# A change to a kernel

A Trainium2 kernel in Tile for eight cores. Each change is traced through the code before it is run; then its result is given, and at the end why.

## The reference

~~~python
import jax, jax.numpy as jnp
from jax import lax
import numpy as np
D_MODEL = 1024
BATCH = 1
SEQ = 2048
DEPTH = 1
N_MIXERS = 2
N_POOL_LAYERS = (DEPTH + N_MIXERS - 1) // N_MIXERS
N_LRU_LAYERS = DEPTH // N_MIXERS
N_META = 16
POOL_WINDOWS = (2, 4, 8, 16)
N_POOL_GROUPS = len(POOL_WINDOWS)
POOL_GROUP = D_MODEL // N_POOL_GROUPS
LRU_WIDTH = D_MODEL
LRU_HEADS = 4
LRU_HEAD_DIM = LRU_WIDTH // LRU_HEADS
LRU_C = 8.0
CONV_WIDTH = 4
CONV_LEFT = 1
N_DIRS = 2
N_EXPERTS = 16
CAPACITY_FACTOR = 2
D_EXPERT = 2048
RMS_EPS = 1e-6
kernel_name = "hybrid_pool_rglru_ec_moe_encoder"
def _rmsnorm(x, g):
    xf = x.astype(jnp.float32)
    y = xf * lax.rsqrt(jnp.mean(xf * xf, axis=-1, keepdims=True) + RMS_EPS)
    return (y * g.astype(jnp.float32)).astype(x.dtype)
def _pool_mixer(u, w, scale):
    B, T, _ = u.shape
    uf = u.astype(jnp.float32)
    cs = jnp.pad(jnp.cumsum(uf, axis=1), ((0, 0), (1, 0), (0, 0)))
    t = jnp.arange(T)
    outs = []
    for g, win in enumerate(POOL_WINDOWS):
        sl = slice(g * POOL_GROUP, (g + 1) * POOL_GROUP)
        lo = jnp.clip(t - win // 2, 0, T)
        hi = jnp.clip(t + win - win // 2, 0, T)
        cnt = (hi - lo).astype(jnp.float32)[:, None]
        csg = cs[..., sl]
        mean = (jnp.take(csg, hi, axis=1) - jnp.take(csg, lo, axis=1)) / cnt
        outs.append(mean - uf[..., sl])
    p = jnp.stack(outs, axis=2).astype(u.dtype)
    y = jnp.einsum('btgc,gcd->btgd', p, w).reshape(B, T, D_MODEL)
    return y * scale
def _lru_combine(left, right):
    a1, b1 = left
    a2, b2 = right
    return a1 * a2, a2 * b1 + b2
def _rglru_mixer(u, w_in, conv_w, conv_b, w_gates, b_gates, lam, w_out):
    B, T, _ = u.shape
    xy = jnp.einsum('btd,de->bte', u, w_in)
    xb, yb = jnp.split(xy, 2, axis=-1)
    xp = jnp.pad(xb, ((0, 0), (CONV_LEFT, CONV_WIDTH - 1 - CONV_LEFT), (0, 0)))
    xc = conv_b + sum(xp[:, k:k + T] * conv_w[k] for k in range(CONV_WIDTH))
    xh = xc.reshape(B, T, LRU_HEADS, LRU_HEAD_DIM)
    xf = xc.astype(jnp.float32)
    hs = []
    for d in range(N_DIRS):
        gl = jnp.einsum('bthi,ghij->gbthj', xh, w_gates[d]) + b_gates[d][:, None, None]
        gates = jax.nn.sigmoid(gl.astype(jnp.float32)).reshape(2, B, T, LRU_WIDTH)
        r, i = gates[0], gates[1]
        log_a = -LRU_C * r * jax.nn.softplus(-lam[d].astype(jnp.float32))
        a = jnp.exp(log_a)
        b = jnp.sqrt(-jnp.expm1(2.0 * log_a)) * (i * xf)
        _, h = lax.associative_scan(_lru_combine, (a, b), axis=1, reverse=(d == 1))
        hs.append(h)
    hsum = (hs[0] + hs[1]).astype(u.dtype)
    return jnp.einsum('bte,ed->btd', hsum * jax.nn.gelu(yb), w_out)
def _expert_choice_ffn(u, router_w, w_gate, w_up, w_down):
    B, T, D = u.shape
    cap = CAPACITY_FACTOR * T // N_EXPERTS
    logits = jnp.einsum('btd,de->bte', u, router_w).astype(jnp.float32)
    aff = jax.nn.softmax(logits, axis=-1)
    g, idx = lax.top_k(jnp.swapaxes(aff, 1, 2), cap)
    flat_idx = idx.reshape(B, N_EXPERTS * cap)
    xs = jax.vmap(lambda ub, ib: ub[ib])(u, flat_idx).reshape(B, N_EXPERTS, cap, D)
    hid = jax.nn.silu(jnp.einsum('becd,edf->becf', xs, w_gate)) * \
        jnp.einsum('becd,edf->becf', xs, w_up)
    ys = jnp.einsum('becf,efd->becd', hid, w_down) * g[..., None].astype(u.dtype)
    out = jax.vmap(lambda yb, ib: jnp.zeros((T, D), u.dtype).at[ib].add(yb))(
        ys.reshape(B, N_EXPERTS * cap, D), flat_idx)
    return out
def setup_float32(seed: int = 0) -> dict:
    key = jax.random.key(0)
    ks = jax.random.split(key, 20)
    f32 = jnp.float32
    nrm = lambda k, s: jax.random.normal(k, s, f32)
    R, H, hd = LRU_WIDTH, LRU_HEADS, LRU_HEAD_DIM
    a8 = jax.random.uniform(ks[12], (N_LRU_LAYERS, N_DIRS, R), f32, 0.9, 0.999)
    s = a8 ** (1.0 / LRU_C)
    lam = jnp.log(s) - jnp.log1p(-s)
    return {
        "x": nrm(ks[0], (BATCH, SEQ, D_MODEL)),
        "meta_tokens": nrm(ks[1], (N_META, D_MODEL)),
        "norm_mix": 1.0 + 0.02 * nrm(ks[2], (DEPTH, D_MODEL)),
        "norm_ffn": 1.0 + 0.02 * nrm(ks[3], (DEPTH, D_MODEL)),
        "norm_final": 1.0 + 0.02 * nrm(ks[4], (D_MODEL,)),
        "pool_w": nrm(ks[5], (N_POOL_LAYERS, N_POOL_GROUPS, POOL_GROUP, POOL_GROUP)) * POOL_GROUP ** -0.5,
        "pool_scale": 1.0 + 0.02 * nrm(ks[6], (N_POOL_LAYERS, D_MODEL)),
        "lru_w_in": nrm(ks[7], (N_LRU_LAYERS, D_MODEL, 2 * R)) * D_MODEL ** -0.5,
        "lru_conv_w": nrm(ks[8], (N_LRU_LAYERS, CONV_WIDTH, R)) * CONV_WIDTH ** -0.5,
        "lru_conv_b": 0.01 * nrm(ks[9], (N_LRU_LAYERS, R)),
        "lru_w_gates": nrm(ks[10], (N_LRU_LAYERS, N_DIRS, 2, H, hd, hd)) * hd ** -0.5,
        "lru_b_gates": 0.01 * nrm(ks[11], (N_LRU_LAYERS, N_DIRS, 2, H, hd)),
        "lru_lambda": lam,
        "lru_w_out": nrm(ks[13], (N_LRU_LAYERS, R, D_MODEL)) * R ** -0.5,
        "router_w": nrm(ks[14], (DEPTH, D_MODEL, N_EXPERTS)) * D_MODEL ** -0.5,
        "moe_w_gate": nrm(ks[15], (DEPTH, N_EXPERTS, D_MODEL, D_EXPERT)) * D_MODEL ** -0.5,
        "moe_w_up": nrm(ks[16], (DEPTH, N_EXPERTS, D_MODEL, D_EXPERT)) * D_MODEL ** -0.5,
        "moe_w_down": nrm(ks[17], (DEPTH, N_EXPERTS, D_EXPERT, D_MODEL)) * D_EXPERT ** -0.5,
    }
def reference_float32(x, meta_tokens, norm_mix, norm_ffn, norm_final, pool_w, pool_scale,
              lru_w_in, lru_conv_w, lru_conv_b, lru_w_gates, lru_b_gates, lru_lambda,
              lru_w_out, router_w, moe_w_gate, moe_w_up, moe_w_down):
    B = x.shape[0]
    meta = jnp.broadcast_to(meta_tokens.astype(x.dtype)[None], (B, N_META, D_MODEL))
    h = jnp.concatenate([meta, x], axis=1)
    for i in range(DEPTH):
        u = _rmsnorm(h, norm_mix[i])
        j = i // N_MIXERS
        if i % N_MIXERS == 0:
            h = h + _pool_mixer(u, pool_w[j], pool_scale[j])
        else:
            h = h + _rglru_mixer(u, lru_w_in[j], lru_conv_w[j], lru_conv_b[j],
                                 lru_w_gates[j], lru_b_gates[j], lru_lambda[j], lru_w_out[j])
        h = h + _expert_choice_ffn(_rmsnorm(h, norm_ffn[i]), router_w[i],
                                   moe_w_gate[i], moe_w_up[i], moe_w_down[i])
    h = _rmsnorm(h, norm_final)
    return h[:, N_META:]
_drawn_inputs = setup_float32
def setup_float32(seed=0):
    import zlib
    import numpy as np
    out = dict(_drawn_inputs(seed))
    spreads = {}
    factors = {'meta_tokens': 6.924,
     'norm_mix': 3.501,
     'norm_ffn': 4.969,
     'norm_final': 2.862,
     'pool_scale': 3.45}
    for name, (base, spread) in spreads.items():
        noise = np.random.default_rng([zlib.crc32(name.encode()), seed]).standard_normal(out[name].shape)
        drawn = base * np.exp(spread * noise) if base else spread * noise
        out[name] = __import__('jax').numpy.asarray(drawn.astype(out[name].dtype))
    for name, factor in factors.items():
        out[name] = (out[name] * factor).astype(out[name].dtype)
    return out
def setup_inputs():
    return {k: jnp.asarray(v).astype(jnp.bfloat16) for k, v in setup_float32(0).items()}
def reference(**inputs):
    out = reference_float32(**{k: v.astype(jnp.float32) for k, v in inputs.items()})
    return jax.tree.map(lambda v: v.astype(jnp.bfloat16), out)
~~~

## The kernel

This version passes the check below. Parts that the changes do not touch are left out, as marked.

~~~python
import numpy as np
import ml_dtypes
import concourse.bass as bass
import concourse.expressions as ex
from concourse import mybir
from concourse.replica_groups import CoreAddress, get_dma_mask_from_physical, logical_to_physical_core_id
ACT = mybir.ActivationFunctionType
ALU = mybir.AluOpType
F32, BF16, FP16, I32 = mybir.dt.float32, mybir.dt.bfloat16, mybir.dt.float16, mybir.dt.int32
AX = mybir.AxisListType
D, T, TL, CAP = 1024, 2064, 258, 258
KX = (112, 96, 96)
J0, J1 = (0, 59, 155), (120, 216, 258)
OFF = (0, 120, 277)
NB = 380
SEGS = ((0, 0, 120, True), (1, 59, 120, False), (1, 120, 216, True), (2, 155, 216, False), (2, 216, 258, True))
WINS = (2, 4, 8, 16)
GROUPS = [list(range(8))]
NPASS = 6
KEY_LO = -104.0
EPS = 1e-6
NRING, NPRE = 12, 5
NEARLY = 5
CH = (256, 256, 256, 256)
def input_shard_spec():
    c = ("core_a", "core_b", "hbm")
    return {
        "moe_w_gate": (None, c, None, None),
        "moe_w_up": (None, c, None, None),
        "moe_w_down": (None, c, None, None),
    }
def _band_table():
    tab = np.zeros((8, 112, 5, NB), np.float32)
    for r in range(8):
        s = min(max(258 * r - 24, 0), 1760)
        for k in range(3):
# ... lines 37 to 43 left out
            tab[r, :, 4, cols] = eq
            for g, w in enumerate(WINS):
                lo = np.clip(tout - w // 2, 0, T)
                hi = np.clip(tout + w - w // 2, 0, T)
                band = (tin[:, None] >= lo) & (tin[:, None] < hi)
                tab[r, :, g, cols] = band / (hi - lo).astype(np.float32)[None] - eq
    return tab.astype(ml_dtypes.bfloat16)
C_ID, C_JM, C_J1, C_TRI, C_IOTA, C_V, C_G1, C_GL, C_GW, C_J17, C_K, C_END = 0, 128, 144, 145, 231, 317, 365, 366, 383, 400, 401, 412
GRID = (-104.0, -60.0, -40.0, -28.0, -20.0, -15.0, -12.0, -10.0, -8.5, -7.2, -6.0, -5.0, -4.2, -3.5, -2.8, -2.0, -1.0, 0.5)
def _const_table():
    c = np.zeros((128, C_END), np.float32)
    c[:, C_ID:C_ID + 128] = np.eye(128)
# ... lines 56 to 74 left out
    c[:, C_K + 10] = (-j + 3) * f[5]
    return c
def kernel(tc, ins, outs):
    nc = tc.nc
    out = outs[0]
    band_d = nc.inline_tensor(_band_table().reshape(8, 112, 5 * NB), name="bandtab")
    const_d = nc.inline_tensor(_const_table(), name="consttab")
    pid = nc.sync.partition_id()
    s0 = ex.smin(ex.smax(pid * 258 - 24, 0), 1760)
    SYNC = mybir.DependencyInfo(mybir.DependencyClass.Sync, mybir.DependencyReason.DATA)
    def after(inst, *others):
        for o in others:
            tc.add_manual_dep(inst.ins, o.ins.name, SYNC, reason="order")
    NOSYNC = mybir.DependencyInfo(mybir.DependencyClass.NoSync, mybir.DependencyReason.DATA)
    def behind_of(inst, *others):
        for o in others:
            tc.add_manual_dep(inst.ins, o.ins.name, NOSYNC, reason="issue order")
    from contextlib import ExitStack
    with ExitStack() as es:
        dram = es.enter_context(tc.tile_pool(name="dram", bufs=1, space=bass.MemoryType.DRAM))
        cst = es.enter_context(tc.sbuf_pool(name="cst", bufs=1))
        wring = es.enter_context(tc.sbuf_pool(name="wring", bufs=NRING))
        sel = es.enter_context(tc.sbuf_pool(name="sel", bufs=1))
        big = es.enter_context(tc.sbuf_pool(name="big", bufs=1))
        big2 = es.enter_context(tc.sbuf_pool(name="big2", bufs=2))
        rot = es.enter_context(tc.sbuf_pool(name="rot", bufs=2))
        rot4 = es.enter_context(tc.sbuf_pool(name="rot4", bufs=4))
        psm = es.enter_context(tc.psum_pool(name="psm", bufs=4))
        pst = es.enter_context(tc.psum_pool(name="pst", bufs=2))
        pss = es.enter_context(tc.psum_pool(name="pss", bufs=2))
        def mmtile(name):
            return psm.tile([128, 512], F32, name=name, tag="mm")
        def smtile(name):
            return pss.tile([128, 512], F32, name=name, tag="sm")
        def ring(name):
            return wring.tile([128, 4128], BF16, name=name, tag="w")
        r0, r1, r2, r3, r4 = [ring(f"pre{i}") for i in range(NPRE)]
        H = r0[0:112, 0:3072].rearrange("p (k d) -> p k d", k=3)
        band = r1[0:112, 0:5 * NB].rearrange("p (g j) -> p g j", g=5)
        GS = r1[0:112, 5 * NB:9 * NB].rearrange("p (g j) -> p g j", g=4)
        h1T = r2[:, 0:2064].rearrange("p (c j) -> p c j", c=8)
        sqT = r2[:, 2064:4128].rearrange("p (c j) -> p c j", c=8)
        pT = r3[:, 0:2064].rearrange("p (c j) -> p c j", c=8)
        xT = r3[:, 2064:4128].rearrange("p (c j) -> p c j", c=8)
        scr = big.tile([128, 6144], BF16, name="scr", tag="scr")
        M1 = scr[0:86, 0:2064].rearrange("p (c m j) -> p c m j", m=86, j=2)
        def scratch(lo, parts, n):
            return scr[0:parts, lo:lo + 2 * n].bitcast(F32)
        onesb = cst.tile([128, 128], BF16, name="onesb")
        nc.vector.memset(onesb[:], 1.0)
        epst = cst.tile([128, 1], F32, name="epst")
        nc.vector.memset(epst[:], EPS)
        ssq = sel.tile([128, 3], F32, name="ssq")
        rstd = sel.tile([128, 3], F32, name="rstd")
        nc.vector.memset(ssq[:], 1024.0)
        nc.scalar.preload_act_table_set("natural_log_exp_and_others")
        g24 = cst.tile([24, 128], BF16, name="g24")
        nc.scalar.dma_start(out=H[96:112, 0, :], in_=ins["meta_tokens"][:, :])
        for k in range(3):
            nc.sync.dma_start(out=H[0:96, k, :], in_=ins["x"][0][bass.ds(s0 + 96 * k, 96), :])
        ct = cst.tile([128, C_END], F32, name="ct")
        nc.scalar.dma_start(out=ct[:], in_=const_d[:, :])
        nc.sync.dma_start(out=r1[0:112, 0:5 * NB], in_=band_d[bass.ds(pid, 1), :, :].rearrange("o p f -> (o p) f"))
        for i, nm in enumerate(("norm_mix", "norm_ffn", "pool_scale")):
            nc.gpsimd.dma_start(out=g24[8 * i:8 * i + 8, :], in_=ins[nm][0].rearrange("(k p) -> k p", p=128))
        rw = cst.tile([128, 8, 16], BF16, name="rw")
        nc.gpsimd.dma_start(out=rw[:], in_=ins["router_w"][0].rearrange("(k p) e -> p k e", p=128))
        wp = r4[:, 0:2048].rearrange("p (c d) -> p c d", c=8)
        last_load = nc.sync.dma_start(out=wp, in_=ins["pool_w"][0].rearrange("g (c p) d -> p (g c) d", p=128))
        gfb = cst.tile([128, D], BF16, name="gfb")
        nc.sync.dma_start(out=gfb[:], in_=ins["norm_final"][:].rearrange("(o d) -> o d", o=1).broadcast_to([128, D]))
        pw = mmtile("pw")
        for _ in range(54):
            nc.tensor.matmul(pw[:, 0:128], lhsT=onesb[:], rhs=onesb[:], start=True, stop=True)
        nload = [0]
        late = []
        def load_w(e):
            wg, wu, wd = [], [], []
            def one(nm, src, shape_k, lst):
                t = ring(nm)
                tv = t[:, 0:4096].rearrange("p (k f) -> p k f", k=shape_k)
                dm = nc.sync.dma_start(out=tv, in_=src)
                nload[0] += 1
                if nload[0] > NEARLY:
                    after(dm, *late)
                lst.append(tv)
            for fc in range(4):
                for nm, lst in (("moe_w_gate", wg), ("moe_w_up", wu)):
                    one(f"{nm}{e}{fc}", ins[nm][0, e].rearrange("(k p) f -> p k f", p=128)[:, :, fc * 512:(fc + 1) * 512], 8, lst)
                    yield
            for fc in range(4):
                one(f"wd{e}{fc}", ins["moe_w_down"][0, e].rearrange("(k p) d -> p k d", p=128)[:, fc * 4:(fc + 1) * 4, :], 4, wd)
                yield
            W.append((wg, wu, wd))
        W = []
        lw0 = load_w(0)
        for _ in range(NEARLY):
            next(lw0)
        junk, junk2 = r0[:, 3072:4096], r2[:, 0:1024]
        nc.scalar.activation(out=junk[0:112, :], in_=H[0:112, 0, :], func=ACT.Square, accum_out=ssq[0:112, 0:1])
        nc.vector.scalar_tensor_tensor(out=junk2[0:96, :], in0=H[0:96, 1, :], scalar=1.0, in1=H[0:96, 1, :], op0=ALU.mult, op1=ALU.mult, accum_out=ssq[0:96, 1:2])
        nc.scalar.activation(out=junk[0:96, 0:640], in_=H[0:96, 2, 0:640], func=ACT.Square, accum_out=ssq[0:96, 2:3])
        ssx = sel.tile([128, 1], F32, name="ssx")
        nc.vector.scalar_tensor_tensor(out=junk2[0:96, 0:384], in0=H[0:96, 2, 640:1024], scalar=1.0, in1=H[0:96, 2, 640:1024], op0=ALU.mult, op1=ALU.mult, accum_out=ssx[0:96, :])
        ssq_i = nc.vector.tensor_tensor(out=ssq[0:96, 2:3], in0=ssq[0:96, 2:3], in1=ssx[0:96, :], op=ALU.add)
        nc.scalar.activation(out=rstd[:], in_=ssq[:], func=ACT.Ln, scale=1.0 / D, bias=epst[:])
        nc.scalar.activation(out=rstd[:], in_=rstd[:], func=ACT.Exp, scale=-0.5)
        for k in range(3):
            cs = slice(OFF[k], OFF[k] + J1[k] - J0[k])
            nc.vector.tensor_scalar(out=GS[0:KX[k], :, cs], in0=band[0:KX[k], 0:4, cs], scalar1=rstd[0:KX[k], k:k + 1], scalar2=None, op0=ALU.mult)
        identb = cst.tile([128, 128], BF16, name="identb")
        nc.vector.tensor_copy(out=identb[:], in_=ct[:, C_ID:C_ID + 128])
        identf = ct[:, C_ID:C_ID + 128]
        gT = pst.tile([128, 24], BF16, name="gT", tag="tr")
        nc.tensor.transpose(gT[:], g24[:], identb[0:24, 0:24])
        gcol = cst.tile([128, 24], F32, name="gcol")
        after(nc.vector.tensor_copy(out=gcol[:], in_=gT[:]), ssq_i)
        rwg = cst.tile([128, 8, 17], BF16, name="rwg")
        nc.gpsimd.memset(rwg[:], 0.0)
        nc.gpsimd.tensor_tensor(out=rwg[:, :, 0:16], in0=rw[:], in1=gcol[:, 8:16].unsqueeze(2).broadcast_to([128, 8, 16]), op=ALU.mult)
        sq17 = cst.tile([128, 17], BF16, name="sq17")
        nc.gpsimd.memset(sq17[:], 0.0)
        nc.gpsimd.memset(sq17[:, 16:17], 1.0)
        jmh = cst.tile([128, 16], FP16, name="jmh")
        nc.gpsimd.tensor_copy(out=jmh[:], in_=ct[:, C_JM:C_JM + 16])
        onesh = cst.tile([128, 128], FP16, name="onesh")
        nc.gpsimd.memset(onesh[:], 1.0)
        triM = cst.tile([128, 86], BF16, name="triM")
        nc.gpsimd.tensor_copy(out=triM[:], in_=ct[:, C_TRI:C_TRI + 86])
        iotaX = cst.tile([86, 86, 2], BF16, name="iotaX")
        nc.gpsimd.tensor_copy(out=iotaX[:], in_=ct[0:86, C_IOTA:C_IOTA + 86].unsqueeze(2).broadcast_to([86, 86, 2]))
        zrow = cst.tile([128, 688], BF16, name="zrow")
        nc.gpsimd.memset(zrow[:], 0.0)
        def banded(ps, dt, rhs):
            for k, a, b, st in SEGS:
                o = OFF[k] - J0[k]
                nc.tensor.matmul(ps[:, a:b], lhsT=H[0:KX[k], k, dt * 128:(dt + 1) * 128], rhs=rhs[0:KX[k], o + a:o + b], start=st, stop=True, skip_group_check=True)
        for c in range(8):
            ps = mmtile("psx")
            banded(ps, c, band[:, 4, :])
            if c % 2:
                nc.scalar.copy(out=xT[:, c, :], in_=ps[:, 0:TL])
            else:
                nc.vector.tensor_copy(out=xT[:, c, :], in_=ps[:, 0:TL])
        for c in range(8):
            ps = mmtile("psp")
            banded(ps, c, GS[:, c // 2, :])
            if c % 2:
                nc.scalar.activation(out=pT[:, c, :], in_=ps[:, 0:TL], func=ACT.Copy, scale=gcol[:, c:c + 1])
            else:
                nc.vector.tensor_scalar(out=pT[:, c, :], in0=ps[:, 0:TL], scalar1=gcol[:, c:c + 1], scalar2=None, op0=ALU.mult)
        plT = smtile("plT")
        def logit_part(dt):
            nc.tensor.matmul(plT[0:17, 0:TL], lhsT=rwg[:, dt, :], rhs=h1T[:, dt, :], start=(dt == 0), stop=False)
            nc.tensor.matmul(plT[0:17, 0:TL], lhsT=sq17[:], rhs=sqT[:, dt, :], start=False, stop=(dt == 7))
        with tc.manual_schedule(engines={mybir.EngineType.PE}):
            for dt in range(8):
                ps = mmtile("psh")
                g = dt // 2
                for c in range(2):
                    nc.tensor.matmul(ps[:, 0:TL], lhsT=wp[:, g * 2 + c, (dt % 2) * 128:(dt % 2 + 1) * 128], rhs=pT[:, g * 2 + c, :], start=(c == 0), stop=(c == 1))
                nc.vector.scalar_tensor_tensor(out=h1T[:, dt, :], in0=ps[:, 0:TL], scalar=gcol[:, 16 + dt:17 + dt], in1=xT[:, dt, :], op0=ALU.mult, op1=ALU.add)
                nc.scalar.activation(out=sqT[:, dt, :], in_=h1T[:, dt, :], func=ACT.Square)
                if dt >= 3:
                    logit_part(dt - 3)
            for dt in range(5, 8):
                logit_part(dt)
        lgT = scratch(2064, 17, TL)
        lgT_i = nc.vector.tensor_copy(out=lgT, in_=plT[0:17, 0:TL])
        plq = smtile("plq")
        for a in range(3):
            nc.tensor.transpose(plq[0:86, a * 17:(a + 1) * 17], lgT.rearrange("e (t a) -> e a t", a=3)[:, a, :], identf[0:17, 0:17])
        lg = plq[0:86, 0:51].rearrange("p (a e) -> p a e", e=17)
        rs2 = sel.tile([86, 3], F32, name="rs2")
        nc.scalar.activation(out=rs2[:], in_=lg[:, :, 16], func=ACT.Ln, scale=1.0 / D, bias=epst[0:86, :])
        nc.scalar.activation(out=rs2[:], in_=rs2[:], func=ACT.Exp, scale=-0.5)
        mx = sel.tile([86, 3], F32, name="mx")
        nc.vector.reduce_max(mx[:], lg[:, :, 0:16], axis=AX.X)
        z = sel.tile([86, 3, 16], F32, name="z")
        nc.vector.tensor_tensor(out=z[:], in0=lg[:, :, 0:16], in1=mx[:].unsqueeze(2).broadcast_to([86, 3, 16]), op=ALU.subtract)
        nc.vector.tensor_tensor(out=z[:], in0=z[:], in1=rs2[:].unsqueeze(2).broadcast_to([86, 3, 16]), op=ALU.mult)
        ez = sel.tile([86, 3, 16], F32, name="ez")
        nc.scalar.activation(out=ez[:], in_=z[:], func=ACT.Exp)
        se = sel.tile([86, 3], F32, name="se")
        nc.vector.reduce_sum(se[:], ez[:], axis=AX.X)
        lse_i = nc.scalar.activation(out=se[:], in_=se[:], func=ACT.Ln)
        allk = []
        for i in range(2):
            krep = scratch(2580 + 768 * i, 86, 384).rearrange("p (a s j) -> p a s j", a=3, s=8)
            nc.vector.tensor_tensor(out=krep, in0=z[:].rearrange("p a (s e) -> p a s e", e=2)[:, :, :, i].unsqueeze(3).broadcast_to([86, 3, 8, 16]),
                                    in1=se[:].unsqueeze(2).unsqueeze(3).broadcast_to([86, 3, 8, 16]), op=ALU.subtract)
            pr = smtile("pr")
            for a in range(3):
                nc.tensor.transpose(pr[:, a * 86:(a + 1) * 86], krep[:, a].rearrange("p s j -> p (s j)"), identf[0:86, 0:86])
            krs = scratch(4116 + 516 * i, 128, TL)
            krs_i = nc.vector.tensor_scalar(out=krs, in0=pr[:, 0:TL], scalar1=KEY_LO, scalar2=None, op0=ALU.max)
            ak = sel.tile([128, TL], F32, name=f"allk{i}")
            with tc.collective(replica_groups=GROUPS, shared_outs=[ak[:]], sems=1) as cc:
                (rcv,) = cc.sems
                inc = cc.remote_dma_broadcast_einops(ak[:], krs, remote_sem=rcv, rearrange="R (S j) f -> S (R j) f", sizes={"j": 16})
                cc.wait_inc(rcv, inc, acquire=[ak[:]])
            allk.append(ak)
        hb = big.tile([86, 3, D], BF16, name="hb")
        ux = big.tile([86, 2, 3, D], BF16, name="ux", tag="ux")
        u2 = ux[:, 0]
        h1T3 = h1T.rearrange("p k (t a) -> p k a t", a=3)
        pth = []
        for a in range(3):
            pt = psm.tile([86, D], BF16, name="pth", tag="mm")
            for dt in range(8):
                after(nc.tensor.transpose(pt[:, dt * 128:(dt + 1) * 128], h1T3[:, dt, a, :], identb[:]), lgT_i)
            u2_i = nc.scalar.activation(out=u2[:, a, :], in_=pt[:], func=ACT.Copy, scale=rs2[:, a:a + 1])
            after(u2_i, lse_i)
            pth.append(pt)
        for a in range(3):
            behind_of(nc.scalar.copy(out=hb[:, a, :], in_=pth[a][:]), u2_i)
        ag = dram.tile([T, D], BF16, name="ag")
        with tc.collective(replica_groups=GROUPS, shared_outs=[ag[:]], sems=1) as cc:
            (rcv,) = cc.sems
            inc = cc.remote_dma_broadcast_einops(ag[:].rearrange("(q a) d -> q (a d)", a=3), u2.rearrange("p a d -> p (a d)"), remote_sem=rcv, repeat="R p f -> S (R p) f")
            cc.wait_inc(rcv, inc, acquire=[ag[:]])
        def prep(i, behind=()):
            ak = allk[i]
            pk = smtile("pk")
            for a in range(3):
                behind_of(nc.tensor.transpose(pk[0:86, a * 128:(a + 1) * 128], ak[:, a * 86:(a + 1) * 86], identf), *behind)
            kt = sel.tile([86, 8, 3], F32, name=f"kt{i}")
            behind_of(nc.vector.tensor_copy(out=kt[:].rearrange("p r a -> p a r"), in_=pk[0:86, 0:384].rearrange("p (a r j) -> p a r j", a=3, j=16)[:, :, :, 0]), *behind)
            gt = sel.tile([86, 24], F32, name=f"gt{i}")
            nc.scalar.activation(out=gt[:], in_=kt[:].rearrange("p r a -> p (r a)"), func=ACT.Exp)
            R = sel.tile([86, 24, 4, 4], BF16, name=f"R{i}")
            nc.gpsimd.memset(R[:, :, 3, :], 0.0)
            nc.gpsimd.tensor_copy(out=R[:, :, 0, 0:2], in_=ct[0:86, C_V:C_V + 48].rearrange("p (c v) -> p c v", v=2))
            nc.gpsimd.tensor_copy(out=R[:, :, 0, 2], in_=gt[:])
            nc.gpsimd.tensor_tensor(out=R[:, :, 0, 3], in0=gt[:], in1=R[:, :, 0, 2], op=ALU.subtract)
            return kt, R
        def warm(n, inst):
            wt = mmtile("wt")
            for _ in range(n):
                behind_of(nc.tensor.matmul(wt[:, 0:128], lhsT=onesb[:], rhs=onesb[:], start=True, stop=True), inst)
        def topk(i, behind=()):
            ak = allk[i]
            thr = ct[:, C_G1:C_G1 + 1]
            idx = base = K = None
            for n in range(NPASS):
                cnt = rot.tile([128, 1], F32, name="cnt")
                jk = rot.tile([128, TL], BF16, name="jk")
                first = nc.vector.tensor_scalar(out=jk[:], in0=ak[:], scalar1=thr, scalar2=None, op0=ALU.is_ge, op1=ALU.add, accum_out=cnt[:])
                if n == 0:
                    after(first, *behind)
                r16 = rot.tile([128, 16], FP16, name="r16")
                r16_i = nc.vector.tensor_tensor(out=r16[:], in0=jmh[:], in1=cnt[:].broadcast_to([128, 16]), op=ALU.mult)
                pc = smtile("pc")
                pc_i = nc.tensor.matmul(pc[:, 0:16], lhsT=onesh[:], rhs=r16[:], start=True, stop=True)
                if i == 0 and n in (1, 3):
                    prepped.append(prep(len(prepped), (pc_i,)))
                if n == 1:
                    K = sel.tile([128, 11], F32, name=f"K{i}")
                    behind_of(nc.vector.tensor_scalar(out=K[:], in0=ct[:, C_K:C_K + 11], scalar1=w0[:], scalar2=None, op0=ALU.mult), r16_i)
                if 1 <= n < NPASS - 1:
                    base = rot.tile([128, 1], F32, name="base")
                    behind_of(nc.vector.tensor_tensor(out=base[:], in0=thr, in1=K[:, 4 + n:5 + n], op=ALU.add), r16_i)
                elif n == NPASS - 1:
                    bb = sel.tile([128, 2], F32, name=f"bb{i}")
                    behind_of(nc.vector.tensor_tensor(out=bb[:], in0=K[:, 9:11], in1=thr.broadcast_to([128, 2]), op=ALU.add), r16_i)
                idx = rot.tile([128, 1], F32, name="idx")
                j16 = rot.tile([128, 17], F32, name="j16")
                nc.vector.tensor_scalar(out=j16[:, 0:16], in0=pc[:, 0:16], scalar1=CAP - 0.5, scalar2=None, op0=ALU.is_ge, op1=ALU.add, accum_out=idx[:])
                t1 = rot.tile([128, 1], F32, name="thr")
                if n == 0:
                    iot = ct[:, C_IOTA:C_IOTA + 17]
                    w0 = sel.tile([128, 1], F32, name=f"w0{i}")
                    nc.vector.scalar_tensor_tensor(out=j16[:], in0=iot, scalar=idx[:], in1=ct[:, C_GW:C_GW + 17], op0=ALU.is_equal, op1=ALU.mult, accum_out=w0[:])
                    lo = sel.tile([128, 1], F32, name=f"lo{i}")
                    nc.vector.scalar_tensor_tensor(out=j16[:], in0=iot, scalar=idx[:], in1=ct[:, C_GL:C_GL + 17], op0=ALU.is_equal, op1=ALU.mult, accum_out=lo[:])
                    nc.vector.scalar_tensor_tensor(out=t1[:], in0=ct[:, C_J17:C_J17 + 1], scalar=w0[:], in1=lo[:], op0=ALU.mult, op1=ALU.add)
                elif n < NPASS - 1:
                    nc.vector.scalar_tensor_tensor(out=t1[:], in0=idx[:], scalar=K[:, n - 1:n], in1=base[:], op0=ALU.mult, op1=ALU.add)
                thr = t1[:]
            if i == 0:
                warm(14, pc_i)
            lohi = sel.tile([128, 2], F32, name=f"lohi{i}")
            nc.vector.scalar_tensor_tensor(out=lohi[:], in0=idx[:].broadcast_to([128, 2]), scalar=K[:, NPASS - 2:NPASS - 1], in1=bb[:], op0=ALU.mult, op1=ALU.add)
            lo, hi = lohi[:, 0:1], lohi[:, 1:2]
            kt, R = prepped[i]
            mk = sel.tile([86, 16, 3], F32, name=f"mk{i}")
            nc.vector.tensor_scalar(out=mk[:, 0:8, :], in0=kt[:], scalar1=hi[0:86], scalar2=None, op0=ALU.is_ge)
            nc.vector.scalar_tensor_tensor(out=mk[:, 8:16, :], in0=kt[:], scalar=lo[0:86], in1=mk[:, 0:8, :], op0=ALU.is_ge, op1=ALU.subtract)
            rs = sel.tile([86, 16], F32, name=f"rs{i}")
            nc.vector.reduce_sum(rs[:], mk[:], axis=AX.X)
            rsb = sel.tile([86, 2, 16], BF16, name=f"rsb{i}")
            nc.vector.tensor_copy(out=rsb[:, 1, :], in_=rs[:])
            nc.vector.tensor_tensor_scan(rsb[:, 0, :], onesb[0:86, 0:16], rs[:], 0.0, ALU.mult, ALU.add)
            pp = smtile("pp")
            nc.tensor.matmul(pp[0:86, 0:16], lhsT=triM[0:86, :], rhs=rsb[:, 1, :], start=True, stop=False)
            pp_i = nc.tensor.matmul(pp[0:86, 0:16], lhsT=onesb[0:86, 0:86], rhs=rsb[:, 0, :], start=False, stop=True)
            if i == 0:
                warm(24, pp_i)
            lp = sel.tile([86, 16, 3], F32, name=f"lp{i}")
# ... lines 374 to 378 left out
            pos = sel.tile([86, 24], F32, name=f"pos{i}")
            nc.vector.scalar_tensor_tensor(out=pos[:], in0=lp[:, 0:8, :].rearrange("p r a -> p (r a)"), scalar=-1.0, in1=lp[:, 8:16, :].rearrange("p r a -> p (r a)"), op0=ALU.add, op1=ALU.add)
            qoh = sel.tile([86, 3, 24], BF16, name=f"qoh{i}")
# ... lines 382 to 384 left out
            m24 = sel.tile([86, 24], BF16, name=f"m24{i}")
# ... lines 386 to 396 left out
            xv = sel.tile([86, 3, 4], F32, name=f"xv{i}")
            xs4 = sel.tile([86, 16], F32, name=f"xs4{i}")
            nc.vector.tensor_copy(out=xs4[:], in_=px[0:86, 0:16])
            nc.vector.tensor_tensor(out=xv[:].rearrange("p q v -> p (q v)"), in0=xs4[:, 0:12], in1=xs4[:, 4:16], op=ALU.subtract)
            tki = sel.tile([86, 3], I32, name=f"tki{i}")
            tki_i = nc.vector.scalar_tensor_tensor(out=tki[:], in0=xv[:, :, 0], scalar=16.0, in1=xv[:, :, 1], op0=ALU.mult, op1=ALU.add)
            gate = sel.tile([86, 3], F32, name=f"gate{i}")
# ... lines 404 to 409 left out
        def transposed(xg, behind=()):
            xsT = rot.tile([128, 8, TL], BF16, name="xsT")
            def evict(dt, src):
                if dt % 2:
                    nc.scalar.activation(out=xsT[:, dt, :], in_=src, func=ACT.Copy, scale=gcol[:, 8 + dt:9 + dt])
                else:
                    nc.vector.tensor_scalar(out=xsT[:, dt, :], in0=src, scalar1=gcol[:, 8 + dt:9 + dt], scalar2=None, op0=ALU.mult)
            if not behind:
                pts = [psm.tile([128, 2, TL], BF16, name="pt2", tag="mm") for _ in range(4)]
# ... lines 419 to 424 left out
            for dt in range(8):
                pt = pst.tile([128, TL], BF16, name="pt", tag="tr")
# ... lines 427 to 430 left out
        dense = [dram.tile([T, w], BF16, name=f"dense{c}") for c, w in enumerate(CH)]
        zeroed = []
        def zero_dense(behind):
            for c, w in enumerate(CH):
                flat = dense[c][:].rearrange("t d -> (t d)")
                n = T * w // 128
                src = zrow[:, 0:n // 6].unsqueeze(1).broadcast_to([128, 6, n // 6])
                zi = nc.sync.dma_start(out=flat.rearrange("(p s f) -> p s f", p=128, s=6), in_=src)
                after(zi, *behind)
                zeroed.append(zi)
        acc = big.tile([86, 3, D], F32, name="acc")
        fsc = sel.tile([86, len(CH), 3], F32, name="fsc")
        scattered = {}
        def expert(i, xsT, tki, gate):
            wg, wu, wd = W[i]
            hid = big.tile([128, 16, TL], BF16, name="hid")
            for f in range(16):
# ... lines 448 to 453 left out
                sg = rot.tile([128, TL], F32, name="sg")
# ... lines 455 to 459 left out
            if i == 1:
                rvs.extend([big2.tile([86, 8, 768], BF16, name="rv"), big2.tile([86, 8, 768], BF16, name="rv"),
                            big.tile([86, 8, 768], BF16, name="rvx", tag="ux"), big.tile([86, 8, 768], BF16, name="rvs", tag="scr")])
                ccx = xstack.enter_context(tc.collective(replica_groups=GROUPS, shared_outs=[t[:] for t in rvs], sems=4))
            def finish_block():
                ysT, ys, dl, c, w, d0 = pending.pop(0)
                pt = pst.tile([128, 3, 128], BF16, name="ptb", tag="tr")
                for q in range(3):
                    nc.tensor.transpose(pt[0:86, q, :], ysT[:, q * 86:(q + 1) * 86], identb[:])
                nc.vector.tensor_tensor(out=ys[:, :, dl * 128:(dl + 1) * 128], in0=pt[0:86], in1=gate[:].unsqueeze(2).broadcast_to([86, 3, 128]), op=ALU.mult)
                if (dl + 1) * 128 == w:
                    chunk_out(i, c, w, d0, ys, tki, ccx)
            for c, w in enumerate(CH):
                ys = rot4.tile([86, 3, w], BF16, name="ys")
                for dl in range(w // 128):
                    dt = d0 // 128 + dl
                    py = mmtile("py")
                    for f in range(16):
                        nc.tensor.matmul(py[:, 0:TL], lhsT=wd[f // 4][:, f % 4, dt * 128:(dt + 1) * 128], rhs=hid[:, f, :], start=(f == 0), stop=(f == 15))
                    ysT = rot.tile([128, TL], BF16, name="ysT")
# ... lines 480 to 485 left out
            xstack.close()
        def chunk_out(i, c, w, d0, ys, tki, ccx):
                dn = dense[c]
                mine = []
# ... lines 490 to 502 left out
                after(ccx.last_trigger, *mine)
                ccx.wait_inc(ccx.sems[c], inc, acquire=[rvs[c][:]])
                tails.append((c, w, d0, rvs[c]))
                sends.append(ccx.last_trigger)
        tails, sends, rvs = [], [], []
        def combine(c, w, d0, rv):
# ... lines 509 to 526 left out
                jf = rot.tile([86, 256], BF16, name="jf")
# ... lines 528 to 539 left out
        for _ in lw0:
# ... lines 541 to 543 left out
        xg1, tki1, gate1, _, gi1 = topk(1, behind=(marks[0],))
        late += gi1
        zero_dense(gi1)
        for _ in load_w(1):
            pass
        for _ in range(15):
# ... lines 550 to 557 left out
        fs = sel.tile([86, 3], F32, name="fs")
# ... lines 559 to 569 left out
        with tc.collective(replica_groups=GROUPS, shared_outs=fa, sems=6) as cc:
            for arm in tc.SwitchCoreId([mybir.EngineType.Pool], n=128):
# ... lines 572 to 577 left out
                if rank == 0:
# ... lines 579 to 582 left out
                    for n in range(6):
                        cc.wait_inc(cc.sems[n], total, acquire=[fa[n]])
        with tc.If(pid == 0):
            for n, (a, h) in enumerate(pieces):
# ... lines 587 to 592 left out
~~~

## The check

Each version is built for the chip and then run in the instruction-level simulator with its race detector on. The run must end, and the outputs must be finite and agree with the reference within bounds. A version can fail by a data race, a semaphore race, a deadlock, NaN or inf, wrong values, a read of memory that it has not written, or a refusal by the build. The simulator fills memory that was never written with NaN and refuses most reads of bytes that still belong to an earlier tile. Tile gives a tile its slot at its first write; tiles of one tag take their slots in the order in which the code first writes them, while other ready work may be reordered; a deadlock over slots is found when the kernel is built.

## Change 1, to the kernel above

~~~diff
--- before.py
+++ after.py
@@ -20,7 +20,7 @@
 KEY_LO = -104.0
 EPS = 1e-6
 NRING, NPRE = 12, 5
-NEARLY = 5
+NEARLY = 3
 CH = (256, 256, 256, 256)
 def input_shard_spec():
     c = ("core_a", "core_b", "hbm")
@@ -106,6 +106,8 @@
             return psm.tile([128, 512], F32, name=name, tag="mm")
         def smtile(name):
             return pss.tile([128, 512], F32, name=name, tag="sm")
+        def trtile(name):
+            return pst.tile([128, 512], F32, name=name, tag="tr")
         def ring(name):
             return wring.tile([128, 4128], BF16, name=name, tag="w")
         r0, r1, r2, r3, r4 = [ring(f"pre{i}") for i in range(NPRE)]
@@ -115,7 +117,7 @@
         h1T = r2[:, 0:2064].rearrange("p (c j) -> p c j", c=8)
         sqT = r2[:, 2064:4128].rearrange("p (c j) -> p c j", c=8)
         pT = r3[:, 0:2064].rearrange("p (c j) -> p c j", c=8)
-        xT = r3[:, 2064:4128].rearrange("p (c j) -> p c j", c=8)
+        psb = r3[:, 2064:2064 + D]
         scr = big.tile([128, 6144], BF16, name="scr", tag="scr")
         M1 = scr[0:86, 0:2064].rearrange("p (c m j) -> p c m j", m=86, j=2)
         def scratch(lo, parts, n):
@@ -128,23 +130,24 @@
         rstd = sel.tile([128, 3], F32, name="rstd")
         nc.vector.memset(ssq[:], 1024.0)
         nc.scalar.preload_act_table_set("natural_log_exp_and_others")
-        g24 = cst.tile([24, 128], BF16, name="g24")
+        g16 = cst.tile([16, 128], BF16, name="g16")
         nc.scalar.dma_start(out=H[96:112, 0, :], in_=ins["meta_tokens"][:, :])
+        for i, nm in enumerate(("norm_mix", "norm_ffn")):
+            nc.scalar.dma_start(out=g16[8 * i:8 * i + 8, :], in_=ins[nm][0].rearrange("(k p) -> k p", p=128))
         for k in range(3):
             nc.sync.dma_start(out=H[0:96, k, :], in_=ins["x"][0][bass.ds(s0 + 96 * k, 96), :])
         ct = cst.tile([128, C_END], F32, name="ct")
-        nc.scalar.dma_start(out=ct[:], in_=const_d[:, :])
+        nc.sync.dma_start(out=ct[:], in_=const_d[:, :])
         nc.sync.dma_start(out=r1[0:112, 0:5 * NB], in_=band_d[bass.ds(pid, 1), :, :].rearrange("o p f -> (o p) f"))
-        for i, nm in enumerate(("norm_mix", "norm_ffn", "pool_scale")):
-            nc.gpsimd.dma_start(out=g24[8 * i:8 * i + 8, :], in_=ins[nm][0].rearrange("(k p) -> k p", p=128))
         rw = cst.tile([128, 8, 16], BF16, name="rw")
         nc.gpsimd.dma_start(out=rw[:], in_=ins["router_w"][0].rearrange("(k p) e -> p k e", p=128))
+        nc.sync.dma_start(out=psb, in_=ins["pool_scale"][0].rearrange("(o d) -> o d", o=1).broadcast_to([128, D]))
         wp = r4[:, 0:2048].rearrange("p (c d) -> p c d", c=8)
-        last_load = nc.sync.dma_start(out=wp, in_=ins["pool_w"][0].rearrange("g (c p) d -> p (g c) d", p=128))
+        for hh in range(2):
+            nc.sync.dma_start(out=wp[:, 4 * hh:4 * hh + 4, :], in_=ins["pool_w"][0, 2 * hh:2 * hh + 2].rearrange("g (c p) d -> p (g c) d", p=128))
         gfb = cst.tile([128, D], BF16, name="gfb")
-        nc.sync.dma_start(out=gfb[:], in_=ins["norm_final"][:].rearrange("(o d) -> o d", o=1).broadcast_to([128, D]))
         pw = mmtile("pw")
-        for _ in range(54):
+        for _ in range(68):
             nc.tensor.matmul(pw[:, 0:128], lhsT=onesb[:], rhs=onesb[:], start=True, stop=True)
         nload = [0]
         late = []
@@ -170,6 +173,7 @@
         lw0 = load_w(0)
         for _ in range(NEARLY):
             next(lw0)
+        nc.sync.dma_start(out=gfb[:], in_=ins["norm_final"][:].rearrange("(o d) -> o d", o=1).broadcast_to([128, D]))
         junk, junk2 = r0[:, 3072:4096], r2[:, 0:1024]
         nc.scalar.activation(out=junk[0:112, :], in_=H[0:112, 0, :], func=ACT.Square, accum_out=ssq[0:112, 0:1])
         nc.vector.scalar_tensor_tensor(out=junk2[0:96, :], in0=H[0:96, 1, :], scalar=1.0, in1=H[0:96, 1, :], op0=ALU.mult, op1=ALU.mult, accum_out=ssq[0:96, 1:2])
@@ -185,10 +189,13 @@
         identb = cst.tile([128, 128], BF16, name="identb")
         nc.vector.tensor_copy(out=identb[:], in_=ct[:, C_ID:C_ID + 128])
         identf = ct[:, C_ID:C_ID + 128]
-        gT = pst.tile([128, 24], BF16, name="gT", tag="tr")
-        nc.tensor.transpose(gT[:], g24[:], identb[0:24, 0:24])
-        gcol = cst.tile([128, 24], F32, name="gcol")
+        gT = pst.tile([128, 16], BF16, name="gT", tag="tr")
+        nc.tensor.transpose(gT[:], g16[:], identb[0:16, 0:16])
+        gcol = cst.tile([128, 16], F32, name="gcol")
         after(nc.vector.tensor_copy(out=gcol[:], in_=gT[:]), ssq_i)
+        for g in range(4):
+            eng = nc.vector if g < 2 else nc.gpsimd
+            eng.tensor_tensor(out=wp[:, 2 * g:2 * g + 2, :], in0=wp[:, 2 * g:2 * g + 2, :], in1=psb[:, g * 256:(g + 1) * 256].unsqueeze(1).broadcast_to([128, 2, 256]), op=ALU.mult)
         rwg = cst.tile([128, 8, 17], BF16, name="rwg")
         nc.gpsimd.memset(rwg[:], 0.0)
         nc.gpsimd.tensor_tensor(out=rwg[:, :, 0:16], in0=rw[:], in1=gcol[:, 8:16].unsqueeze(2).broadcast_to([128, 8, 16]), op=ALU.mult)
@@ -209,35 +216,48 @@
             for k, a, b, st in SEGS:
                 o = OFF[k] - J0[k]
                 nc.tensor.matmul(ps[:, a:b], lhsT=H[0:KX[k], k, dt * 128:(dt + 1) * 128], rhs=rhs[0:KX[k], o + a:o + b], start=st, stop=True, skip_group_check=True)
-        for c in range(8):
-            ps = mmtile("psx")
-            banded(ps, c, band[:, 4, :])
-            if c % 2:
-                nc.scalar.copy(out=xT[:, c, :], in_=ps[:, 0:TL])
-            else:
-                nc.vector.tensor_copy(out=xT[:, c, :], in_=ps[:, 0:TL])
-        for c in range(8):
-            ps = mmtile("psp")
+        psh = {}
+        def identity(dt):
+            psh[dt] = mmtile("psh")
+            banded(psh[dt], dt, band[:, 4, :])
+        def pooled(c):
+            ps = (smtile if c % 2 else trtile)("psp")
             banded(ps, c, GS[:, c // 2, :])
-            if c % 2:
+            if c % 4:
                 nc.scalar.activation(out=pT[:, c, :], in_=ps[:, 0:TL], func=ACT.Copy, scale=gcol[:, c:c + 1])
             else:
                 nc.vector.tensor_scalar(out=pT[:, c, :], in0=ps[:, 0:TL], scalar1=gcol[:, c:c + 1], scalar2=None, op0=ALU.mult)
-        plT = smtile("plT")
+        def mixed(dt):
+            ps, g = psh.pop(dt), dt // 2
+            for c in range(2):
+                nc.tensor.matmul(ps[:, 0:TL], lhsT=wp[:, g * 2 + c, (dt % 2) * 128:(dt % 2 + 1) * 128], rhs=pT[:, g * 2 + c, :], start=False, stop=(c == 1), skip_group_check=True)
+            nc.scalar.copy(out=h1T[:, dt, :], in_=ps[:, 0:TL])
+            nc.vector.tensor_tensor(out=sqT[:, dt, :], in0=h1T[:, dt, :], in1=h1T[:, dt, :], op=ALU.mult)
         def logit_part(dt):
             nc.tensor.matmul(plT[0:17, 0:TL], lhsT=rwg[:, dt, :], rhs=h1T[:, dt, :], start=(dt == 0), stop=False)
             nc.tensor.matmul(plT[0:17, 0:TL], lhsT=sq17[:], rhs=sqT[:, dt, :], start=False, stop=(dt == 7))
         with tc.manual_schedule(engines={mybir.EngineType.PE}):
-            for dt in range(8):
-                ps = mmtile("psh")
-                g = dt // 2
-                for c in range(2):
-                    nc.tensor.matmul(ps[:, 0:TL], lhsT=wp[:, g * 2 + c, (dt % 2) * 128:(dt % 2 + 1) * 128], rhs=pT[:, g * 2 + c, :], start=(c == 0), stop=(c == 1))
-                nc.vector.scalar_tensor_tensor(out=h1T[:, dt, :], in0=ps[:, 0:TL], scalar=gcol[:, 16 + dt:17 + dt], in1=xT[:, dt, :], op0=ALU.mult, op1=ALU.add)
-                nc.scalar.activation(out=sqT[:, dt, :], in_=h1T[:, dt, :], func=ACT.Square)
-                if dt >= 3:
-                    logit_part(dt - 3)
-            for dt in range(5, 8):
+            for dt in range(4):
+                identity(dt)
+            for c in range(4):
+                pooled(c)
+            for dt in range(0, 4, 2):
+                mixed(dt)
+                mixed(dt + 1)
+                identity(dt + 4)
+                identity(dt + 5)
+                pooled(dt + 4)
+                pooled(dt + 5)
+            plT = smtile("plT")
+            logit_part(0)
+            logit_part(1)
+            mixed(4)
+            mixed(5)
+            logit_part(2)
+            logit_part(3)
+            mixed(6)
+            mixed(7)
+            for dt in range(4, 8):
                 logit_part(dt)
         lgT = scratch(2064, 17, TL)
         lgT_i = nc.vector.tensor_copy(out=lgT, in_=plT[0:17, 0:TL])
@@ -258,7 +278,10 @@
         se = sel.tile([86, 3], F32, name="se")
         nc.vector.reduce_sum(se[:], ez[:], axis=AX.X)
         lse_i = nc.scalar.activation(out=se[:], in_=se[:], func=ACT.Ln)
-        allk = []
+        allk = [sel.tile([128, TL], F32, name=f"allk{i}") for i in range(2)]
+        ag = dram.tile([T, D], BF16, name="ag")
+        xk = ExitStack()
+        cc0 = xk.enter_context(tc.collective(replica_groups=GROUPS, shared_outs=[allk[0][:], allk[1][:], ag[:]], sems=3))
         for i in range(2):
             krep = scratch(2580 + 768 * i, 86, 384).rearrange("p (a s j) -> p a s j", a=3, s=8)
             nc.vector.tensor_tensor(out=krep, in0=z[:].rearrange("p a (s e) -> p a s e", e=2)[:, :, :, i].unsqueeze(3).broadcast_to([86, 3, 8, 16]),
@@ -268,12 +291,8 @@
                 nc.tensor.transpose(pr[:, a * 86:(a + 1) * 86], krep[:, a].rearrange("p s j -> p (s j)"), identf[0:86, 0:86])
             krs = scratch(4116 + 516 * i, 128, TL)
             krs_i = nc.vector.tensor_scalar(out=krs, in0=pr[:, 0:TL], scalar1=KEY_LO, scalar2=None, op0=ALU.max)
-            ak = sel.tile([128, TL], F32, name=f"allk{i}")
-            with tc.collective(replica_groups=GROUPS, shared_outs=[ak[:]], sems=1) as cc:
-                (rcv,) = cc.sems
-                inc = cc.remote_dma_broadcast_einops(ak[:], krs, remote_sem=rcv, rearrange="R (S j) f -> S (R j) f", sizes={"j": 16})
-                cc.wait_inc(rcv, inc, acquire=[ak[:]])
-            allk.append(ak)
+            inc = cc0.remote_dma_broadcast_einops(allk[i][:], krs, remote_sem=cc0.sems[i], rearrange="R (S j) f -> S (R j) f", sizes={"j": 16})
+            cc0.wait_inc(cc0.sems[i], inc, acquire=[allk[i][:]])
         hb = big.tile([86, 3, D], BF16, name="hb")
         ux = big.tile([86, 2, 3, D], BF16, name="ux", tag="ux")
         u2 = ux[:, 0]
@@ -288,11 +307,10 @@
             pth.append(pt)
         for a in range(3):
             behind_of(nc.scalar.copy(out=hb[:, a, :], in_=pth[a][:]), u2_i)
-        ag = dram.tile([T, D], BF16, name="ag")
-        with tc.collective(replica_groups=GROUPS, shared_outs=[ag[:]], sems=1) as cc:
-            (rcv,) = cc.sems
-            inc = cc.remote_dma_broadcast_einops(ag[:].rearrange("(q a) d -> q (a d)", a=3), u2.rearrange("p a d -> p (a d)"), remote_sem=rcv, repeat="R p f -> S (R p) f")
-            cc.wait_inc(rcv, inc, acquire=[ag[:]])
+        inc = cc0.remote_dma_broadcast_einops(ag[:].rearrange("(q a) d -> q (a d)", a=3), u2.rearrange("p a d -> p (a d)"), remote_sem=cc0.sems[2], repeat="R p f -> S (R p) f")
+        cc0.wait_inc(cc0.sems[2], inc, acquire=[ag[:]])
+        rows_sent = cc0.last_trigger
+        xk.close()
         def prep(i, behind=()):
             ak = allk[i]
             pk = smtile("pk")
@@ -305,7 +323,7 @@
             R = sel.tile([86, 24, 4, 4], BF16, name=f"R{i}")
             nc.gpsimd.memset(R[:, :, 3, :], 0.0)
             nc.gpsimd.tensor_copy(out=R[:, :, 0, 0:2], in_=ct[0:86, C_V:C_V + 48].rearrange("p (c v) -> p c v", v=2))
-            nc.gpsimd.tensor_copy(out=R[:, :, 0, 2], in_=gt[:])
+            behind_of(nc.gpsimd.tensor_copy(out=R[:, :, 0, 2], in_=gt[:]), rows_sent)
             nc.gpsimd.tensor_tensor(out=R[:, :, 0, 3], in0=gt[:], in1=R[:, :, 0, 2], op=ALU.subtract)
             return kt, R
         def warm(n, inst):
~~~

### Trace

1. The diff, hunk by hunk.
   - `NEARLY` 5 to 3: early loads in tag `w`.
   - `trtile`: a `[128, 512]` F32 tile in PSUM tag `tr`.
   - `xT` gives way to `psb = r3[:, 2064:2064 + D]`.
   - `g24` becomes `g16`; norm loads move to the scalar queue and `ct` to sync; `pool_scale` is loaded by broadcast into `psb`; `wp` loads in two halves; 68 warm matmuls.
   - `gfb` loads after the early weights.
   - `gT` and `gcol` shrink to 16 columns; `wp` is multiplied in place by `psb`.
   - The front end is rewritten: `identity`, `pooled` and `mixed` use tags `mm`, `sm` and `tr`; `xT` and its evictions are removed.
   - `allk` and `ag` are made early; three collectives become `cc0` with `sems=3`.
   - The `ag` broadcast uses `cc0.sems[2]`; `rows_sent` is kept.
   - `prep` puts one Pool copy behind `rows_sent`.

2. Weight ring. `NRING` is 12; five `pre` tiles plus three early ones take 8 slots, where 5 + 5 = 10 were taken before. Does `if nload[0] > NEARLY: after(dm, *late)` add a wait that cannot be met? For the three early calls `nload` is 1, 2, 3, so none is gated. The fourth load onward is created at `for _ in lw0:`, whose neighbours are left out; `late += gi1` is printed only later. Two empty slots remain either way, and no printed line makes the top-k depend on a weight load.

3. `psb` bytes. `r3` is 4128 wide; `pT` takes 0:2064 and `psb` 2064:3088. They are disjoint. The writer is the sync DMA `out=psb`, and `[1, 1024]` broadcast to 128 rows matches `[128, D]`. Its readers are the four multiplies, in group order: `psb[:, g * 256:(g + 1) * 256]` over `wp[:, 2 * g:2 * g + 2, :]`. `wp` holds `(g c)` by `d`, so the factor falls on output column `g*256 + d`, which is what `y * scale` asks for. Groups 2 and 3 run on GpSimd with both operands in SBUF, which is legal. The scaled weights are read later by `mixed`, a tracked read-after-write.

4. `g16` and `gcol`. Rows 0-7 are `norm_mix` and 8-15 `norm_ffn`. Printed uses are `gcol[:, c:c + 1]`, `gcol[:, 8:16]` and `gcol[:, 8 + dt:9 + dt]`, at most column 15. The old read `gcol[:, 16 + dt:17 + dt]` is removed with its instruction. The transpose operand `identb[0:16, 0:16]` matches 16 input partitions.

5. PSUM space. `trtile` is 512 × 4 = 2048 bytes, one bank. Pools: `psm` 4, `pst` 2, `pss` 2, in total 8 banks of 8.

6. Can the slots deadlock? `mm`: `pw`, then `psh0` to `psh3`; `psh3` takes the slot of `pw`, whose matmuls precede it on PE. `tr`: `gT`, `psp0`, then `psp2` in the slot of `gT` once `gcol` is copied. `gcol` waits for `ssq_i`, which needs only loads and squares. `sm`: `psp1`, `psp3`.
   Middle trip: `mixed(0)` needs `pT[0]` and `pT[1]`, already pooled; its scalar copy frees `psh0`, then `identity(4)` takes that slot. `pooled(4)` needs `psp0` evicted and `pooled(5)` needs `psp1` evicted. The second trip repeats this with `psh6`, `psh7`, `psp6`, `psp7`.
   Last: `plT` follows `psp7` in `sm`, so it takes the slot of `psp5`, whose eviction needs only `gcol`. `mixed(6)` needs `pT[6]` and `pT[7]`, pooled earlier. The PE order never waits on a later PE instruction.

7. Accumulation in `psh`. `identity(dt)` runs `banded`, then `mixed` adds two matmuls with `start=False` over `ps[:, 0:TL]`. Are the written-bits of all 258 columns set at that moment? The Trainium skill's PSUM page states that a first-of-group matmul clears the bits, not the data, over the whole 2 KiB bank in the quadrants it writes, and that a later matmul without the flag overwrites where a bit is clear.
   Bits after each entry of `SEGS` for `psh0`, all 128 output partitions:
   - (0, 0, 120, True): all cleared, then 0:120 set.
   - (1, 59, 120, False): adds on 59:120; 0:120 set.
   - (1, 120, 216, True): the bank is cleared; only 120:216 set. Data in 0:120 stays.
   - (2, 155, 216, False): adds on 155:216; 120:216 set.
   - (2, 216, 258, True): the bank is cleared; only 216:258 set.
   So columns 0:216 hold correct x data with clear bits.

8. What `mixed(0)` then does. Its c=0 matmul has `start=False`: on 0:216 it overwrites the identity data and sets the bits; on 216:258 it adds. Its c=1 matmul adds everywhere. Result: 216 of 258 columns hold only the scaled pool projection without the residual, and 42 columns hold the full sum. Does anything restore x? `nc.scalar.copy(out=h1T[:, dt, :], in_=ps[:, 0:TL])` copies the bank as it is; the removed `in1=xT[:, dt, :], ... op1=ALU.add` was the separate addition. Nothing else adds x.

9. Does the order between tiles change this? PE is under `manual_schedule`, and the order identity 0-3, pooled 0-3, mixed 0 is as written. Matmuls into other tiles use other banks, since two live tiles do not share a slot. The same five segments run for each `identity(dt)`, dt = 0 to 7, so every dt loses the residual on 0:216. The old use of `banded` was safe because each start came after the preceding column group was finished and nothing was added afterwards.

10. Is it finite? The overwritten values are finite matmul outputs from written SBUF. `sqT` is their square, and the logs of sums of squares stay finite. So the fault shows as numbers, not NaN: `hb`, `u2`, the router logits and hence the expert choice all derive from the wrong `h1T`.

11. Engines around the new evictions. The scalar copy reads PSUM; the Vector `sqT` multiply reads `h1T` from SBUF after it, a tracked dependency. `junk2 = r2[:, 0:1024]` overlaps `h1T`, but its writes come earlier in the code and are tracked.

12. `cc0`. Each broadcast has its own semaphore: `cc0.sems[0]`, `[1]` and `[2]`, each with its own `wait_inc` acquiring `allk[0]`, `allk[1]` and `ag`. No count is shared. Sources `krs` at 4116 + 516·i and `u2` are unchanged, and the last range ends at 4632 + 516 = 5148, inside 6144. `xk.close()` follows the third wait. `rows_sent` is a trigger instruction used through `.ins`, as `after(ccx.last_trigger, *mine)` uses one; the Pool copy behind it comes later in the code, so no cycle appears.

13. Weighing. The lost residual in steps 7 and 8 happens on every schedule and on every core, with no race or unwritten read before it. No printed line suggests a refusal by the build. The remaining doubt is whether the simulator clears bits over the whole bank, as the skill describes, or only over the written columns. The forecast is finite outputs far from the reference.

Verdict before the run: it gives wrong values (chance of passing: 10 in 100).

### Result

The version gave wrong values.

~~~text
AssertionError: relative error 1.780657e-01 > 2e-2
assert 0.1780657291818873 < 0.02
~~~

## Trying a fix

Steps 7 and 8 found this fault: the relative error 1.780657e-01, above 2e-2, matches a residual overwritten on columns 0:216 of each `psh`. The repair must keep all 258 written-bits set until `mixed` adds, so `banded` may use only one start per tile.

~~~diff
--- before.py
+++ after.py
@@ -216,5 +216,5 @@
             for k, a, b, st in SEGS:
                 o = OFF[k] - J0[k]
-                nc.tensor.matmul(ps[:, a:b], lhsT=H[0:KX[k], k, dt * 128:(dt + 1) * 128], rhs=rhs[0:KX[k], o + a:o + b], start=st, stop=True, skip_group_check=True)
+                nc.tensor.matmul(ps[:, a:b], lhsT=H[0:KX[k], k, dt * 128:(dt + 1) * 128], rhs=rhs[0:KX[k], o + a:o + b], start=(st and a == 0), stop=True, skip_group_check=True)
         psh = {}
         def identity(dt):
~~~

The first segment clears the bank and sets 0:120. The segments at 120 and 216 then find clear bits and overwrite, and the overlaps 59:120 and 155:216 add, so `mixed` adds to x on all 258 columns. `pooled` gets the same sums as before. No slot, count or space changes. The remaining risk is that rounding `wp` to bf16 after the `psb` multiply flips choices of the router; that seems small against the bound. Chance of passing: 88 in 100.

The patched version passed the check.

The run confirms that one start per bank restores the residual and that rounding the scaled `wp` to bf16 stays within the bound; the patched version was not run on a chip. The patch cures the fault, adds no order and gives up no part of the change. Setting the flags of the segments at 120 and 216 in `SEGS` to `False` would mend the same place.

## Why change 1 failed

The rule is the one in the Trainium skill's PSUM page that step 7 uses: each start clears the written-bits of the whole bank in its quadrants, so a later matmul without start overwrites where they are clear. A chip would be harmed too, by the same page. The kernel before the change added nothing more to a bank once `banded` had filled it, and added `xT` on Vector.

The trace in hindsight. The verdict was right. Steps 7 and 8 decided it and hold: the five segments run by hand leave bits set only on 216:258 before `mixed`. One count is false: step 2 says that two ring slots stay empty either way, but with 5 + 3 of 12 taken four stay empty, and two did only before the change; the verdict did not rest on it. The doubt in step 13, whether clearing covers the whole bank or only the written columns, is settled for the simulator: the patched version differs from the failing one only in where start is set, and with column-wise clearing the failing version would have kept x. Step 2 rested partly on left-out lines around `for _ in lw0:`, and said so; the patched version keeps that part unchanged and passed, so no slot deadlock lay there.

To carry over. When a change makes later matmuls accumulate onto a PSUM bank filled in several column ranges, replay the written-bits range by range: on trn2 each start clears the bits of the whole bank in the quadrants it writes, so no start there may come between the filling of a range and a matmul that must add to it. One start, on the first matmul into those quadrants of the bank, is enough, since the other ranges find their bits clear and overwrite.
